# A change to a kernel

A Trainium2 kernel in raw Bass. Each change is traced through the code before it is run; then its result is given, and at the end why.

## The inputs

From the reference program:

~~~python
D_MODEL = 1024
BATCH = 1
SEQ = 512
DEPTH = 2
N_EVEN = (DEPTH + 1) // 2
N_ODD = DEPTH // 2
ALPHA = (2 * DEPTH) ** 0.25
BETA = (8 * DEPTH) ** -0.25
LN_EPS = 1e-5
SC_WIDTH = D_MODEL
SC_KERNEL = 3
SSM_INNER = D_MODEL
SSM_HEADDIM = 64
SSM_HEADS = SSM_INNER // SSM_HEADDIM
SSM_GROUPS = 2
SSM_STATE = 128
SSM_CONV = 4
SSM_CHUNK = 128
SSM_XBC = SSM_INNER + 2 * SSM_GROUPS * SSM_STATE
MIX0_IN = 3 * SC_WIDTH + SSM_INNER + SSM_XBC + SSM_HEADS
MIX0_OUT = SC_WIDTH + SSM_INNER
FOX_HEADS = 16
FOX_HEADDIM = D_MODEL // FOX_HEADS
FOX_WIDTH = FOX_HEADS * FOX_HEADDIM
FOX_IN = 3 * FOX_WIDTH + FOX_HEADS
FOX_BLOCK = 128
D_FF = 2816
FFN_KERNEL = 3
DEPTH_2 = 1
HEAD_DIM = 64
DIFF_HEADS = 8
DIFF_VDIM = 2 * HEAD_DIM
NSA_HEADS = 16
NSA_GROUPS = 4
NSA_HPG = NSA_HEADS // NSA_GROUPS
CMP_BLOCK = 32
CMP_STRIDE = 16
CMP_HIDDEN = 256
SEL_BLOCK = 64
SEL_TOP = 16
WINDOW = 512
FORCED_SCORE = 1e4
D_FF_2 = 4 * D_MODEL
ROPE_THETA = 10000.0
EPS = 1e-6
Q_BLOCK = 128
def setup_inputs(seed=0):
    out = dict(first_inputs(seed))
    for name, value in second_inputs(seed + 1).items():
        if name != "x":
            out[name + "_2"] = value
    return out
def setup_inputs(seed=0):
    import zlib
    import numpy as np
    out = dict(_drawn_inputs(seed))
    spreads = {}
    factors = {'ssm_conv_b': 5.913,
     'ssm_d': 2.97,
     'ssm_norm_g': 8.0,
     'ffn_conv_b': 8.0,
     'ln_mix_g_2': 3.545,
     'diff_q_norm_g_2': 6.493,
     'diff_k_norm_g_2': 6.451,
     'diff_lambda_q1_2': 7.604,
     'diff_lambda_k1_2': 6.443,
     'diff_lambda_q2_2': 3.028,
     'diff_subln_g_2': 7.355,
     'nsa_q_norm_g_2': 8.0,
     'nsa_k_norm_g_2': 8.0,
     'cmp_pos_k_2': 8.0,
     'cmp_pos_v_2': 3.751,
     'ln_mlp_g_2': 3.297}
    for name, (base, spread) in spreads.items():
        noise = np.random.default_rng([zlib.crc32(name.encode()), seed]).standard_normal(out[name].shape)
        drawn = base * np.exp(spread * noise) if base else spread * noise
        out[name] = __import__('jax').numpy.asarray(drawn.astype(out[name].dtype))
    for name, factor in factors.items():
        out[name] = (out[name] * factor).astype(out[name].dtype)
    return out
~~~

## The kernel

This version passes the check below. Parts that the changes do not touch are left out, as marked.

~~~python
import math
from collections import namedtuple
from contextlib import ExitStack
import numpy as np
import concourse.bass as bass
from concourse import mybir
F32, F32R, BF16 = mybir.dt.float32, mybir.dt.float32r, mybir.dt.bfloat16
ALU = mybir.AluOpType
ACT = mybir.ActivationFunctionType
AX = mybir.AxisListType.X
P = 128
SEQ, DM = 512, 1024
NC_ = SEQ // P
KT = DM // P
# ... lines 15 to 17 left out
HEADS, HD = 16, 64
# ... lines 19 to 21 left out
FT = DFF // P
# ... lines 23 to 26 left out
NSA_G = 4
# ... lines 28 to 31 left out
def build(nc, A, out):
# ... lines 33 to 66 left out
    PCOL = place("PCOL", [P, 608])
# ... lines 68 to 72 left out
    EPS = place("EPS", [P, 2])
# ... lines 74 to 76 left out
    LAM = place("LAM", [P, 8])
# ... lines 78 to 82 left out
    DEC = place("DEC", [P, 3, 64], at=gt_at)
# ... lines 84 to 91 left out
        return place(name, shape, dt, at=arena + int(kb * 1024))
    PS = ctx.enter_context(nc.psum_tensor("PS", [P, 8, 512], F32))
    C_SC, C_SSM, C_SSMB, C_NG, C_MG2, C_ML2, C_SUB = 0, 24, 72, 84, 92, 100, 108
    C_LMG, C_LMB, C_LFG, C_LFB = 128, 144, 160, 176
    C_FW, C_FB = 256, 520
# ... lines 97 to 106 left out
    def lo(dve, b, U, i, u):
# ... lines 108 to 120 left out
    def unit_fm(pe, b, U, i, u, o, ah, al, tile_ready=None):
# ... lines 122 to 155 left out
    def unit_pair(pe, b, banks, tile_ready, ah=XH, al=XL, early=None):
# ... lines 157 to 167 left out
    def unit_tm(pe, b, U, i, u, banks, k0, before=None, tile_ready=None):
# ... lines 169 to 238 left out
    def ring_step(fn, e, name, i, u):
        U, bodies = size[name]
        if name == final and isinstance(i, int) and U * i + u + 2 >= U * bodies:
            return
        fn(e, first[name], U, i, u)
    def loop(e, name, body, peel=0, peel_last=False):
# ... lines 245 to 248 left out
        if cut > peel:
            with e.Fori(peel, cut) as i:
# ... lines 251 to 257 stand in the diff
        passed[key] = passed.get(key, 0) + 1
        e.drain().then_inc(stage_end, 1)
        if not wait:
            return
        e.wait_ge(stage_end, 4 * passed[key])
# ... lines 263 to 424 left out
        return turn(norm_s, ev=1, cent=cent, sq=KT, ssq=4, var=1, std=1, dg=1, bc=1, tmp=KT, hi=KT, xl=KT)
# ... lines 426 to 428 left out
    def fold_pe(pe, bank, tile, ready, done, n=2):
# ... lines 430 to 458 left out
    def evac_act(act, s, bank, nth, scale=FOLD):
# ... lines 460 to 542 left out
        return (name, turn(tail_s, bank=6))
    def bank_ready(tail):
        name, s = tail
        def wait(e, m):
# ... lines 547 to 559 left out
    def kmajor_pe(pe, name, ah, al, behind=None, tail=None, fresh=True, arrives=None):
# ... lines 561 to 582 left out
    def split_only(fn, e, name):
        def body(i):
            for u in range(size[name][0]):
                ring_step(fn, e, name, i, u)
        loop(e, name, body)
# ... lines 588 to 629 left out
    def ffn_up_dve(dve, l, s):
# ... lines 631 to 633 left out
        def body(i):
            for u in range(4):
# ... lines 636 to 644 left out
                bias = PCOL[:, ds(C_FB + l * 44 + (u % 2) * FT + j, 1)]
# ... lines 646 to 828 left out
    N_GATE, N_Z, N_OUT = 24, 8, 8
# ... lines 830 to 834 left out
    def mixer_unit_pe(pe, n):
# ... lines 836 to 849 left out
        else:
            half, i = divmod(n - N_GATE - N_Z, 4)
# ... lines 852 to 954 left out
    def mixer_act(act):
        for n in range(N_GATE + N_Z + N_OUT):
# ... lines 957 to 970 left out
            if 9 <= n < 25 and n % 2 == 1:
# ... lines 972 to 975 left out
                for hh in range(2):
                    for c in range(NC_):
                        col = c * 16 + 2 * k + hh
                        last = act.activation(EM[:, hh, c * P:(c + 1) * P], PS[:, 3 + hh, c * P:(c + 1) * P], ACT.Exp,
                                              bias=DEC[:, 2, col:col + 1])
# ... lines 981 to 1021 left out
        for hh in range(2):
# ... lines 1023 to 1038 left out
    def mixer_dve(dve):
        dve.memset(CHP[:, 0:2], 0.0)
        dve.wait_ge(sd.exps, 1)
        for n in range(N_GATE + N_Z + N_OUT):
# ... lines 1043 to 1085 left out
            if z in (7, 11):
# ... lines 1087 to 1092 left out
                for f in range(4):
                    q = 4 * g + f
                    dve.wait_ge(s.hi, s.at.hi + f + 1)
                    dve.scalar_tensor_tensor(out=YL[:, 8 + q, :], in0=XSF[:, q, :], scalar=PCOL[:, C_NG + q:C_NG + q + 1],
                                             in1=YH[:, 8 + q, :], op0=ALU.mult, op1=ALU.subtract).then_inc(s.xl, 1)
# ... lines 1098 to 1117 left out
                    dve.wait_ge(ga.hi, j)
                dve.tensor_tensor(CY[:, :], CT[:, :], PS[:, 2, :], ALU.mult).then_inc(ga.y, 1)
# ... lines 1120 to 1126 stand in the diff
                    pe.wait_ge(s.left, s.at.left + 4 * (q - 2) + c + 1)
# ... lines 1128 to 1133 stand in the diff
        act.wait_ge(unit_done, first[name] + 4 * q + 4)
        for c in range(NC_):
            act.activation(dst[:, c, 512 * q:512 * q + 512], PS[:, 4 * (q % 2) + c, :], ACT.Copy).then_inc(s.left, 1)
    def tm_act(act, name, s, dst, beside=None):
        for q in range(size[name][1]):
            for u in range(4):
                ring_step(hi, act, name, q, u)
                if beside is not None:
                    beside(act, 4 * q + u)
            tm_copies(act, name, s, dst, q)
    left_s = shared("left", "left")
    def foxqk_pe(pe):
        name, s = "foxqk", fq
        def body(i):
            if at_start(i, 0):
                unit_pair(pe, first[name], (PS[:, 0, :], PS[:, 1, :]), normed(pe, n1))
            else:
                for u in range(2):
                    pe.wait_ge(s.left, s.at.left + 2 * i + u + 1)
                    unit_fm(pe, first[name], 2, i, u, PS[:, u, :], XH, XL)
                    if isinstance(i, int) and u == 0:
                        narrow_turn_pe(pe, nr[1], 4, 16, NCUM).then_inc(fg.f, 1)
# ... lines 1156 to 1164 left out
    OUT = 7
# ... lines 1166 to 1169 left out
        chunk, at = PTAT[b]
# ... lines 1171 to 1174 left out
    def pair_turn(n, per_out=1):
        return turn(pair_s, sc=3 * n, mx=3 * n, ex=3 * n, rw=3 * n, nr=3 * n, tr=5 * n, pa=2 * n,
                    pd=3 * n, pv=n, oa=n // per_out, od=n // per_out)
    def pair_scores_pe(pe, s, t, sub, query, key, bias=None):
        if 3 * t + sub >= 2:
            pe.wait_ge(s.ex, s.at.ex + 3 * t + sub - 1)
        for hh in range(2):
            for k, (qb, c0) in enumerate(SUBS[sub]):
                pe.matmul(pair_score(t, sub, hh, c0 + qb * P, P), IDB[:, :], MROW[:, :],
                          start=k == 0, stop=False, skip_group_check=True)
        for qb, c0 in SUBS[sub]:
            n = (qb + 1) * P
            if bias is not None:
                for hh in range(2):
                    pe.matmul(pair_score(t, sub, hh, c0, n), *bias(t, hh, n), start=False, stop=False,
                              skip_group_check=True)
        for qb, c0 in SUBS[sub]:
            n = (qb + 1) * P
            for hh in range(2):
                last = pe.matmul(pair_score(t, sub, hh, c0, n), query(t, hh, qb), key(t, hh, n), start=False,
                                 stop=True, skip_group_check=True)
        last.then_inc(s.sc, 1)
    COPIED = {2: ("pa", 1), 4: ("pa", 2), 0: ("pd", 1), 1: ("pd", 2), 3: ("pd", 3)}
    def pair_turn_pe(pe, s, t, chunk, Px):
# ... lines 1199 to 1208 left out
        for hh, b, at in CHUNKS[chunk]:
            for qb in range(b, NC_):
                c = at + (qb - b) * P
                last = pe.transpose(PS[:, 4 + j % 3, c:c + P], Px[:, t % 2, hh, POFF[qb] + b * P:POFF[qb] + (b + 1) * P],
                                    IDF[:, :])
        last.then_inc(s.tr, 1)
    def pair_values_pe(pe, s, t, opens, PTx, value):
        pe.wait_ge(s.pa, s.at.pa + 2 * t + 2)
        pe.wait_ge(s.pd, s.at.pd + 3 * t + 3)
        for b in range(NC_):
            for hh in range(2):
# ... lines 1220 to 1230 stand in the diff
                if k % per_out == 0 and o >= 1:
                    pe.wait_ge(s.od, s.at.od + o)
# ... lines 1233 to 1242 stand in the diff
                    pair_turn_pe(pe, s, t - 1, chunk, Px)
    def pair_exps_act(act, s, t, sub, Px, chunks=5):
        i = 3 * t + sub
        act.wait_ge(s.mx, s.at.mx + i + 1)
        if sub == 0 and t >= 2:
            act.wait_ge(s.tr, s.at.tr + chunks * (t - 1))
        for qb, c0 in SUBS[sub]:
            n = (qb + 1) * P
            for hh in range(2):
                col = 8 * (t % 2) + NMCOL[qb] + hh
                last = act.activation(Px[:, t % 2, hh, POFF[qb]:POFF[qb] + n], pair_score(t, sub, hh, c0, n),
                                      ACT.Exp, bias=NM[:, col:col + 1], accum_out=RS[:, col:col + 1])
        last.then_inc(s.ex, 1)
    def pair_copy(e, s, t, chunk, PTx):
        e.wait_ge(s.tr, s.at.tr + 5 * t + chunk + 1)
# ... lines 1258 to 1274 stand in the diff
    def pair_maxima_dve(dve, s, t, sub):
        i = 3 * t + sub
        dve.wait_ge(s.sc, s.at.sc + i + 1)
        for qb, c0 in SUBS[sub]:
            n = (qb + 1) * P
            col = 8 * (t % 2) + NMCOL[qb]
            last = dve.tensor_reduce(NM[:, col:col + 2], PS[:, 2 * (i % 2):2 * (i % 2) + 2, c0:c0 + n], AX, ALU.max, negate=True)
        last.then_inc(s.mx, 1)
    def pair_weights_dve(dve, s, t, sub):
        i = 3 * t + sub
        dve.wait_ge(s.ex, s.at.ex + i + 1)
        if t >= 2:
            dve.wait_ge(s.nr, s.at.nr + i - 5)
# ... lines 1288 to 1295 stand in the diff
                pair_weights_dve(dve, s, t, 0)
            if 1 <= t <= n:
                dve.tensor_copy(*pair_copy(dve, s, t - 1, 0, PTx)).then_inc(s.pd, 1)
            if t < n:
                pair_weights_dve(dve, s, t, 1)
            if 1 <= t <= n:
                dve.tensor_copy(*pair_copy(dve, s, t - 1, 1, PTx)).then_inc(s.pd, 1)
            if t >= 2 and (t - 2) % per_out == per_out - 1:
                o = (t - 2) // per_out
                dve.wait_ge(s.oa, s.at.oa + o + 1)
                output(o).then_inc(s.od, 1)
            if t < n:
                pair_maxima_dve(dve, s, t, 2)
            if 1 <= t <= n:
                dve.tensor_copy(*pair_copy(dve, s, t - 1, 3, PTx)).then_inc(s.pd, 1)
            if t < n:
                pair_weights_dve(dve, s, t, 2)
    def pair_pool(pool, s, n, Px, gate=None):
        for t in range(n):
            for sub in range(3):
                pool.wait_ge(s.rw, s.at.rw + 3 * t + sub + 1)
# ... lines 1317 to 1323 left out
    VT = a_("VT", 32, [P, NC_, DM])
    KTF = a_("KTF", 48, [P, KT, SEQ])
    QT = a_("QT", 64, [P, KT, SEQ])
    PB = a_("PB", 80, [P, 2, 2, 1280])
    PT = a_("PT", 100, [P, 5, SEQ])
    NCUM = a_("NCUM", 110, [HEADS, SEQ])
    NC2 = a_("NC2", 112, [P, SEQ], F32R)
    SEL = a_("SEL", 114, [P, KT, P], F32R)
    ONE16 = a_("ONE16", 118, [HEADS, SEQ])
    fq = turn(left_s, left=2 + 16)
    fv = turn(left_s, left=8)
    fg = sems("fg", "f w ln sp t1")
    fa = pair_turn(KT)
    def foxqk_act(act):
# ... lines 1338 to 1340 left out
        for i in range(4):
            for u in range(2):
                step(i, u)
                act.activation(QT[:, 2 * i + u, :], PS[:, u, :], ACT.Copy, scale=SCALE).then_inc(fq.left, 1)
                if (i, u) == (1, 1):
                    act.wait_ge(fg.w, 1)
                    act.activation(E_, V_, ACT.Abs)
                    act.drain()
                    act.activation(E_, E_, ACT.Exp, scale=-1.0).then_inc(fg.ln, 1)
                elif (i, u) == (2, 1):
                    act.wait_ge(fg.w, 2)
                    act.activation(LN_, W_, ACT.Ln).then_inc(fg.ln, 1)
        with act.Fori(4, 8) as i:
            for u in range(2):
                step(i, u)
                act.activation(KTF[:, ds(2 * i + (u - 8), 1), :], PS[:, u:u + 1, :], ACT.Copy).then_inc(fq.left, 1)
    def foxqk_stage_act(act):
        act.drain().then_inc(fq.left, 2)
        foxqk_act(act)
    def foxqk_stage_dve(dve):
        def body(i):
            for u in range(2):
# ... lines 1363 to 1368 left out
                elif n == 2:
                    dve.wait_ge(fg.f, 1)
# ... lines 1371 to 1374 left out
                    dve.drain().then_inc(fg.w, 1)
                elif n == 4:
                    dve.wait_ge(fg.ln, 1)
                    softplus_dve_b(dve, V_, E_, W_, R_, Q_)
                    dve.drain().then_inc(fg.w, 1)
                elif n == 6:
                    dve.wait_ge(fg.ln, 2)
                    dve.tensor_tensor(DTA, R_, LN_, ALU.add).then_inc(fg.sp, 1)
        loop(dve, "foxqk", body, peel=4)
    def foxv_stage_pe(pe):
        pe.wait_ge(fg.sp, 1)
# ... lines 1386 to 1394 stand in the diff
        dve.wait_ge(fg.t1, 1)
        dve.tensor_tensor_scan(NCUM[:, :], ONE16[:, :], PS[0:16, 5, :], 0.0, ALU.mult, ALU.add)
        dve.drain()
        for r in (0, HD):
            dve.tensor_copy(NC2[r:r + 16, :], NCUM[:, :])
        dve.drain()
        for r in (0, HD):
            dve.tensor_tensor(NC2[r + 32:r + 48, :], NCUM[:, :], NC2[0:16, :], ALU.subtract)
        for r in range(4):
# ... lines 1404 to 1423 stand in the diff
    OL = a_("OL", 16, [P, KT, SEQ], F32R)
    def rope_tables_pool(pool, RAB, TABC, gain, s):
# ... lines 1426 to 1463 left out
    DQF = a_("DQF", 48, [P, KT, SEQ])
    DKF = a_("DKF", 64, [P, KT, SEQ])
# ... lines 1466 to 1470 left out
    PBD = a_("PBD", 88, [P, 2, 2, 1280])
# ... lines 1472 to 1476 left out
    rd = turn(rope_s, tab=2, ss=4, rt=4, rope=16, tr=16, ev=16)
    da = turn(pair_s, sc=24, mx=24, ex=24, rw=24, nr=24, tr=24, pa=16, pd=8, pv=8, oa=8, cb=24)
    bd = first["dq"]
    def dleft_of(e, bank, body):
        e.wait_ge(ld.left, ld.at.left + 4 * body + bank + 1)
    def dturn_pe(pe, tiles, bank):
        for k in tiles:
# ... lines 1484 to 1486 left out
            last.then_inc(rd.tr, 1)
    def dturned_act(act, tiles, bank):
        for k in tiles:
            dst, f, scale = (DQF, k, SCALE) if k < KT else (DKF, k - KT, 1.0)
            act.wait_ge(rd.tr, rd.at.tr + k + 1)
            act.activation(dst[:, f, :], PS[:, bank + f % 4, :], ACT.Copy, scale=scale).then_inc(rd.ev, 1)
    def dproj_pe(pe):
        for n in range(24):
            body, u = divmod(n, 4)
            def before(c):
                if body in (2, 3):
# ... lines 1498 to 1503 stand in the diff
                dleft_of(pe, 3, body - 1)
                pe.wait_ge(rd.rope, rd.at.rope + k + 4)
# ... lines 1506 to 1509 left out
    def dproj_act(act):
        load_table(act, TABD)
        for n in range(24):
            hi(act, bd, 0, 0, n)
            body, u = divmod(n, 4)
            if n == 1:
                act.wait_ge(dl.a, 1)
                act.activation(LAM[:, 3:5], LAM[:, 1:3], ACT.Exp).then_inc(dl.b, 1)
            elif u == 3:
                dst = (TQ, TK, DV)[body // 2]
                for c in range(NC_):
                    act.activation(dst[:, c, 512 * (body % 2):512 * (body % 2) + 512], PS[:, 4 * (body % 2) + c, :],
                                   ACT.Copy).then_inc(ld.left, 1)
            if n in (6, 11, 16, 20):
                k = (6, 11, 16, 20).index(n)
                act.wait_ge(rd.ss, rd.at.ss + k + 1)
                act.activation(TINY[:, 128 + 32 * k:160 + 32 * k], TINY[:, 32 * k:32 * k + 32], ACT.Sqrt,
                               bias=EPS[:, 1:2], scale=1.0 / HD).then_inc(rd.rt, 1)
# ... lines 1528 to 1533 stand in the diff
        return per(T[:, c, 512 * (body % 2):512 * (body % 2) + 512], 8), TINY[:, 8 * h:8 * h + 8], c
    def dss_dve(dve, halves):
        for h in halves:
            t, ss, _ = dhalf(h)
            if h % 4 == 0:
                dleft_of(dve, 3, h // 4)
            head_ss_chunk(dve, t, ss, TMPD)
            if h % 4 == 3:
                dve.drain().then_inc(rd.ss, 1)
    def drope_dve(dve, h):
        t, ss, c = dhalf(h)
        if h % 4 == 0:
            k = h // 4
            dve.wait_ge(rd.rt, rd.at.rt + k + 1)
            dve.reciprocal(TINY[:, 32 * k:32 * k + 32], TINY[:, 128 + 32 * k:160 + 32 * k])
            dve.drain()
        rope_chunk(dve, t, t, 8, RABQ if h < 8 else RABK, c, ss, TMPD)
# ... lines 1551 to 1558 stand in the diff
            if n == 0:
                for k in range(2):
                    dve.tensor_tensor(TINY[:, 64 * k:64 * k + 64], BCP[:, B_LAM + 128 * k:B_LAM + 128 * k + 64],
                                      BCP[:, B_LAM + 128 * k + 64:B_LAM + 128 * k + 128], ALU.mult)
                dve.drain()
                dve.tensor_reduce(LAM[:, 1:3], TINY[:, 0:128].rearrange("p (k d) -> p k d", k=2), AX, ALU.add)
                dve.drain().then_inc(dl.a, 1)
            elif n == 2:
                dve.wait_ge(dl.b, 1)
                dve.tensor_tensor(LAM[:, 0:1], LAM[:, 4:5], LAM[:, 3:4], ALU.subtract)
                dve.drain()
                dve.tensor_scalar(LAM[:, 0:1], LAM[:, 0:1], -LAMBDA_INIT, None, ALU.add)
                dve.drain()
# ... lines 1572 to 1577 stand in the diff
        pool.wait_ge(tabs, 16)
        rope_tables_pool(pool, RABQ, TABD, B_GAIN["dq"], rd.tab)
        rope_tables_pool(pool, RABK, TABD, B_GAIN["dk"], rd.tab)
    DCHUNKS = (((0, 0),), ((1, 0), (3, 384)), ((2, 0),))
    DPAT = {0: (0, 0), 1: (1, 0), 2: (2, 0), 3: (1, 384)}
    def diff_turn_pe(pe, t, chunk):
        if chunk == 0:
            pe.wait_ge(da.cb, da.at.cb + 3 * t + 3)
        for b, at in DCHUNKS[chunk]:
# ... lines 1587 to 1590 left out
        last.then_inc(da.tr, 1)
    def diff_values_pe(pe, t):
        pe.wait_ge(da.pa, da.at.pa + 2 * t + 2)
        pe.wait_ge(da.pd, da.at.pd + t + 1)
        if t:
            pe.wait_ge(da.oa, da.at.oa + t)
        for qb in range(NC_):
            for b in range(qb + 1):
                chunk, at = DPAT[b]
                at += (qb - b) * P
# ... lines 1601 to 1616 stand in the diff
            if t == 1:
                dleft_of(pe, 3, 5)
                pe.wait_ge(rd.rope, rd.at.rope + 16)
                dturn_pe(pe, range(12, 16), 4)
                pe.wait_ge(rd.ev, rd.at.ev + 16)
# ... lines 1622 to 1628 left out
    def diff_copy(e, t, chunk):
        e.wait_ge(da.tr, da.at.tr + 3 * t + chunk + 1)
        if t:
            e.wait_ge(da.pv, da.at.pv + t)
        w = 256 if chunk == 2 else SEQ
# ... lines 1634 to 1641 stand in the diff
            if t >= 2:
                act.wait_ge(da.pv, da.at.pv + t - 1)
                act.activation(OD[:, :, (t - 2) * P:(t - 1) * P],
                               PS[:, OUT, :].rearrange("p (c d) -> p c d", c=NC_), ACT.Copy).then_inc(da.oa, 1)
            if 1 <= t <= KT:
                act.activation(*diff_copy(act, t - 1, 1), ACT.Copy).then_inc(da.pa, 1)
            if t < KT:
                pair_exps_act(act, da, t, 2, PBD, 3)
            if 1 <= t <= KT:
                act.activation(*diff_copy(act, t - 1, 2), ACT.Copy).then_inc(da.pa, 1)
    def diff_combine_dve(dve, t, sub):
        dve.wait_ge(da.nr, da.at.nr + 3 * t + sub + 1)
        for qb, _ in SUBS[sub]:
            col = 8 * (t % 2) + NMCOL[qb]
            p0, p1 = (PBD[:, t % 2, hh, POFF[qb]:POFF[qb] + (qb + 1) * P] for hh in range(2))
            last = dve.scalar_tensor_tensor(out=p0, in0=p0, scalar=RW[:, col:col + 1], in1=p1, op0=ALU.mult, op1=ALU.add)
# ... lines 1658 to 1664 stand in the diff
            if t < KT:
                pair_maxima_dve(dve, da, t, 1)
                pair_weights_dve(dve, da, t, 0)
            if t:
                dve.tensor_copy(*diff_copy(dve, t - 1, 0)).then_inc(da.pd, 1)
# ... lines 1670 to 1675 stand in the diff
    def diff_pool(pool):
        for t in range(KT):
            for sub in range(3):
                pool.wait_ge(da.rw, da.at.rw + 3 * t + sub + 1)
                for qb, _ in SUBS[sub]:
                    col = 8 * (t % 2) + NMCOL[qb] + 1
                    p = PBD[:, t % 2, 1, POFF[qb]:POFF[qb] + (qb + 1) * P]
                    pool.tensor_scalar(p, p, RW[:, col:col + 1], LAM[:, 0:1], ALU.mult, ALU.mult)
                pool.drain().then_inc(da.nr, 1)
    GA, GB, GC = 12, 28, 36
    STEPS2 = 44
# ... lines 1687 to 1692 left out
    QF = a_("QF", 40, [P, KT, SEQ])
    KD = [a_("KSD", 0, [P, NSA_G, SEQ]), a_("KWD", 8, [P, NSA_G, SEQ])]
# ... lines 1695 to 1713 left out
    sl, rq, rk = turn(rope_s, ss=1, rt=1), turn(rope_s, tab=1, ss=2, rt=2, rope=8, tr=8, ev=8), \
        turn(rope_s, tab=2, ss=2, rt=2, rope=8, tr=8, ev=8)
    sl_od = sem("sl_od")
    sp2 = sems("sp2", "tr hi lo")
# ... lines 1718 to 1720 left out
    sgn = sem("sgn")
# ... lines 1722 to 1776 left out
    def cscores_pe(pe, groups):
        for g in groups:
            for k in range(2 * NC_):
                qb, j = divmod(k, 2)
                for r in range(2):
                    half = slice(r * HD, (r + 1) * HD)
# ... lines 1783 to 1785 left out
    def key_turn_pe(pe, b, banks):
        pe.wait_ge(rk.rope, rk.at.rope + NC_ * (b + 1))
        for g in range(NSA_G):
            for c in range(NC_):
                last = pe.transpose(PS[:, banks[g], c * P:(c + 1) * P], flat(keys_twice(b, c)[:, g, :, :]), IDF[:, :])
            last.then_inc(rk.tr, 1)
    def gate2_bank(m):
        return m % 2 if m < 6 else m - 2
    def mix2_unit_pe(pe, n):
        if n < GA or GB <= n < GC:
            body, u = (n // 4, n % 4) if n < GA else (3 + (n - GB) // 4, n % 4)
            bank = BODY[body]
            def before(c):
# ... lines 1799 to 1803 left out
                elif body == 3:
                    pe.wait_ge(rq.ev, rq.at.ev + c + 1)
# ... lines 1806 to 1808 left out
        elif n < GB:
# ... lines 1810 to 1813 left out
            if n == GA:
                pe.wait_ge(sp2.lo, KT)
            unit_fm(pe, b2, 0, 0, n, PS[:, bank, :], *((XH, XL) if gate else (YDH, YDL)))
        else:
            m = n - GC
            if m < 2:
                pe.wait_ge(ca.m, NSA_G)
            elif m < 6:
                pe.wait_ge(sgn, m - 1)
# ... lines 1823 to 1828 stand in the diff
            mix2_unit_pe(pe, n)
            if n == 1:
# ... lines 1831 to 1866 left out
            elif n == 30:
                pe.wait_ge(rq.ev, rq.at.ev + KT)
# ... lines 1869 to 1887 left out
        bank = BODY[body]
# ... lines 1889 to 1893 left out
    def cmp_shift_act(act, n, groups):
        for g in groups:
            half, bank = slice((g % 2) * HD, (g % 2 + 1) * HD), 2 * n + g // 2
# ... lines 1897 to 1910 left out
    def mix2_act(act):
        mix2_dma(act)
        for n in range(STEPS2):
# ... lines 1914 to 1952 left out
            elif n == 18:
                act.wait_ge(cm.ss, 1)
                act.activation(LAM[:, 5:6], LAM[:, 6:7], ACT.Sqrt, bias=EPS[:, 1:2], scale=1.0 / HD).then_inc(cm.rt, 1)
# ... lines 1956 to 1962 left out
            elif n == 21:
                act.wait_ge(cm.kt, 1)
                act.activation(KCF[:, :, :], PS[:, 0, 0:P].rearrange("p (g n) -> p g n", g=NSA_G), ACT.Copy).then_inc(cm.kcf, 1)
# ... lines 1966 to 1971 left out
            elif n in (30, 32):
                for g in range(n - 30, n - 28):
                    act.wait_ge(ca.m, g + 1)
                    act.activation(SC[g], SC[g], ACT.Exp).then_inc(ca.ex, 1)
# ... lines 1976 to 1979 left out
            elif n == 37:
                for g in range(NSA_G):
                    act.wait_ge(ca.tr, g + 1)
                    act.activation(PTC[:, g, :], PS[:, 4 + g, :], ACT.Copy).then_inc(ca.pt, 1)
            elif n == 38:
                keys_act(act, 0, (2, 3, 4, 5))
# ... lines 1986 to 1991 stand in the diff
        if step < NC_:
            head_ss_chunk(dve, head(step), TINY[:, 192 + 8 * step:200 + 8 * step], TMPN)
# ... lines 1994 to 2020 left out
    def keys_ss_dve(dve, b):
        for c in range(NC_):
            head_ss_chunk(dve, per(KN[b][:, c, :], 4), TINY[:, 128 + 32 * b + 4 * c:132 + 32 * b + 4 * c], TMPN)
        dve.drain().then_inc(rk.ss, 1)
    def keys_rope_dve(dve, b, chunks):
        for c in chunks:
            t = per(KN[b][:, c, :], 4)
            rope_chunk(dve, t, keys_twice(b, c), 4, RABKN[b], c, TINY[:, 128 + 32 * b + 4 * c:132 + 32 * b + 4 * c], TMPN)
            dve.drain().then_inc(rk.rope, 1)
# ... lines 2030 to 2087 left out
    def cweights_dve(dve):
        total, inv, scale = (TINY[:, 256 + k * NCH:256 + (k + 1) * NCH] for k in (1, 2, 3))
        dve.wait_ge(ca.ex, NSA_G)
# ... lines 2091 to 2102 left out
    def cscale_dve(dve):
        scale = TINY[:, 256 + 3 * NCH:256 + 4 * NCH]
        for g in range(NSA_G):
            dve.tensor_tensor(SC[g], SC[g], over(scale[:, CN * g:CN * (g + 1)], CN), ALU.mult).then_inc(ca.p, 1)
# ... lines 2107 to 2112 stand in the diff
                dve.tensor_tensor(GD[:, jj, :], GD[:, jj, :], PS[:, 4 + 2 * (jj % 2), :], ALU.mult).then_inc(gd.y, 1)
            if n == 3:
# ... lines 2115 to 2120 left out
            elif 8 <= n <= 11:
                for f in ((0, 1, 2), (3, 4, 5), (6, 7), ())[n - 8]:
                    dve.wait_ge(sp2.hi, f + 1)
                    dve.scalar_tensor_tensor(out=YDL[:, f, :], in0=PS[:, 4 + f % 4, :], scalar=PCOL[:, C_SUB:C_SUB + 1],
                                             in1=YDH[:, f, :], op0=ALU.mult, op1=ALU.subtract).then_inc(sp2.lo, 1)
# ... lines 2126 to 2163 left out
            elif n == 35:
                dve.wait_ge(rk.tab, rk.at.tab + 2)
# ... lines 2166 to 2197 left out
    PN = place("PN", [P, 2, 2, 1280], at=xh_at)
    PTN = place("PTN", [P, 5, SEQ], at=xh_at + 20 * 1024)
    NPAIR = HEADS // 2
    na = pair_turn(2 * NPAIR, 2)
    YNH = a_("YNH", 40, [P, KT, SEQ], F32R)
    YNL = [a_("YNLA", 56, [P, 2, SEQ], F32R), a_("YNLS", 0, [P, NSA_G, SEQ], F32R),
# ... lines 2204 to 2226 stand in the diff
            return GT[:, qb, col:col + 1]
        pair_pool(pool, na, 2 * NPAIR, PN, gate)
# ... lines 2229 to 2231 left out
    mg = sems("mg", "free y hi lo")
    def merge_pe(pe):
        b = first["merge"]
        unit_pair(pe, b, (PS[:, 0, :], PS[:, 1, :]), lambda k: pe.wait_ge(na.od, na.at.od + k + 1), YNH, ynl, em)
# ... lines 2236 to 2249 left out
    def merge_dve(dve):
        early_lo(dve, first["merge"], em)
        for jj in range(KT):
# ... lines 2253 to 2261 left out
            dve.tensor_tensor(MXL[:, jj, :], MT[:, jj % 2, :], MXH[:, jj, :], ALU.subtract).then_inc(mg.lo, 1)
# ... lines 2263 to 2328 left out
    def with_norm(name, ah, al, n, g, b, behind=None, fresh=True, nxt=None):
# ... lines 2330 to 2392 left out
    def residual_act(act, n):
# ... lines 2394 to 2397 left out
        act.activation(OT[:, :, f * P:(f + 1) * P], PS[:, 2 + f % 2, :].rearrange("p (c t) -> p c t", c=NC_),
                       ACT.Copy).then_inc(fin.ev, 1)
# ... lines 2400 to 2434 left out
    def stages(e, kind):
        fns = STAGES[kind]
# ... lines 2437 to 2443 stand in the diff
        (mixer_pe, mixer_act, mixer_dve, None, AHEAD),
        with_norm("out0b", YH[:, 8:16, :], YL[:, 8:16, :], n0, C_LMG, C_LMB, fresh=False,
                  nxt=("up0", e0)),
        (lambda e: ffn_up_pe(e, 0, f0, normed(e, n0), e0),
# ... lines 2448 to 2460 stand in the diff
        (merge_pe, merge_act, merge_dve, None, AHEAD),
        out2_norm(),
        mlp_up("mupa", ua, after=r1, early=eu) + (AHEAD,),
        (lambda e: kmajor_pe(e, "mdna", MH, ML, (ua.relu, ua.at.relu + 2 + 16)), lambda e: split_only(hi, e, "mdna"),
         lambda e: split_only(lo, e, "mdna"), None),
        mlp_up("mupb", ub, add=fin.half, turn_pe=residual_turn_pe, turned_act=residual_act) + (AHEAD,),
        (last_down_pe, lambda e: split_only(hi, e, "mdnb"), last_down_dve, None),
# ... lines 2468 to 2471 left out
    def _(sp):
        x_part(sp, 0, 0, su.xa)
        for name, U, bodies, src in STREAM:
            b = first[name]
            def body(i):
                for u in range(U):
# ... lines 2478 to 2487 left out
                    if not (isinstance(i, int) and b + U * i + u < 2):
                        sp.wait_ge(lo_ready, b + u - 1 + U * i)
                    dst = RAW[:, slot, :].rearrange("p (k c) -> p k c", k=s.shape[1])
                    sp.dma_start(dst, s).then_inc(raw_loaded[slot], 16)
# ... lines 2492 to 2500 left out
        sp.wait_ge(fin.out, NC_)
# ... lines 2502 to 2521 left out
def constants():
    half = HD // 2
# ... lines 2524 to 2537 left out
    for name, value in {**inputs, **constants()}.items():
# ... lines 2539 to 2545 left out
~~~

## The check

Each version is built for the chip and then run in the instruction-level simulator with its race detector on. The run must end, and the outputs must be finite and agree with the reference within bounds. A version can fail by a data race, a semaphore race, a deadlock, NaN or inf, wrong values, a read of memory that it has not written, or a refusal by the build. The simulator fills memory that was never written with NaN and refuses most reads of bytes that still belong to an earlier tile. The race detector takes semaphore waits and drains, with what follows from them, as order. Queue order serves between TensorE's matmuls and transposes, except in the row-tile case below; on another engine it does not order a compute instruction's write after an earlier compute instruction's read, whatever the distance. It also counts as data races, when nothing orders them, two engines on one PSUM bank and 32-partition quadrant, reads included; two matmuls from different row tiles of one tiling mode into one bank and quadrant; and two Pool instructions in which different Q7 cores both read or both write the same 16 partitions, the cores being counted from each operand's start partition. A wait on an engine's compute instruction covers its earlier compute instructions. Most reads of SBUF or PSUM bytes last written under another tensor's name are refused, padding included.

## Change 1, to the kernel above

~~~diff
--- before.py
+++ after.py
@@ -251,7 +251,7 @@
                 body(i)
         if cut < n and cut >= peel:
             body(n - 1)
-    AHEAD = "ahead"
+    AHEAD, ALL = "ahead", "all ahead"
     stage_end = sem("stage_end")
     passed = {}
     def barrier(e, key, wait=True):
@@ -1120,7 +1120,7 @@
             if 0 <= z < KT:
                 dve.wait_ge(zg.silu, z + 1)
                 dve.tensor_tensor(XSF[:, z, :], XSF[:, z, :], ZS[:, z % 2, :], ALU.mult).then_inc(zg.u, 1)
-    def tm_pe(pe, name, s, behind=None, tile_ready=None):
+    def tm_pe(pe, name, s, behind=None, tile_ready=None, ahead_of=None):
         for q in range(size[name][1]):
             def free(c):
                 if q >= 2 or behind == "tm":
@@ -1128,6 +1128,8 @@
                 elif q == 0 and behind == "fm":
                     pe.wait_ge(s.left, s.at.left)
             for u in range(4):
+                if ahead_of is not None:
+                    ahead_of(pe, 4 * q + u)
                 unit_tm(pe, first[name] + 4 * q, 4, 0, u, lambda c: PS[:, 4 * (q % 2) + c, :], 2 * u, free,
                         tile_ready if q == 0 else None)
     def tm_copies(act, name, s, dst, q):
@@ -1220,11 +1222,12 @@
                 last = pe.matmul(PS[64 * hh:64 * hh + 64, OUT, b * P:SEQ], value(t, hh, b), pt_of(PTx, hh, b),
                                  start=opens and b == 0, stop=b == NC_ - 1, skip_group_check=True)
         last.then_inc(s.pv, 1)
-    def pair_pe(pe, s, n, Px, PTx, query, key, value, bias=None, first_values=None, per_out=1):
+    def pair_pe(pe, s, n, Px, PTx, query, key, value, bias=None, first_values=None, per_out=1, begun=0, first_turn=None):
         for t in range(n + 2):
             if t < n:
-                pair_scores_pe(pe, s, t, 0, query, key, bias)
-                pair_scores_pe(pe, s, t, 1, query, key, bias)
+                for sub in range(2):
+                    if t or sub >= begun:
+                        pair_scores_pe(pe, s, t, sub, query, key, bias)
             if t >= 2:
                 k = t - 2
                 o = k // per_out
@@ -1233,10 +1236,12 @@
                 if k % per_out == 0 and first_values is not None:
                     first_values(pe, o)
                 pair_values_pe(pe, s, k, k % per_out == 0 and first_values is None, PTx, value)
+            if t == 1 and first_turn is not None:
+                first_turn(pe)
             if 1 <= t <= n:
                 pair_turn_pe(pe, s, t - 1, 0, Px)
                 pair_turn_pe(pe, s, t - 1, 1, Px)
-            if t < n:
+            if t < n and (t or begun < 3):
                 pair_scores_pe(pe, s, t, 2, query, key, bias)
             if 1 <= t <= n:
                 for chunk in range(2, 5):
@@ -1258,17 +1263,18 @@
         if t:
             e.wait_ge(s.pv, s.at.pv + t)
         return PTx[:, chunk, :], PS[:, 4 + (5 * t + chunk) % 3, :]
-    def pair_act(act, s, n, Px, PTx, output, per_out=1):
+    def pair_act(act, s, n, Px, PTx, output, per_out=1, begun=0):
         for t in range(n + 2):
             if t < n:
-                pair_exps_act(act, s, t, 0, Px)
-                pair_exps_act(act, s, t, 1, Px)
+                for sub in range(2):
+                    if t or sub >= begun:
+                        pair_exps_act(act, s, t, sub, Px)
             if t >= 2 and (t - 2) % per_out == per_out - 1:
                 act.wait_ge(s.pv, s.at.pv + t - 1)
                 output((t - 2) // per_out).then_inc(s.oa, 1)
             if 1 <= t <= n:
                 act.activation(*pair_copy(act, s, t - 1, 2, PTx), ACT.Copy).then_inc(s.pa, 1)
-            if t < n:
+            if t < n and (t or begun < 3):
                 pair_exps_act(act, s, t, 2, Px)
             if 1 <= t <= n:
                 act.activation(*pair_copy(act, s, t - 1, 4, PTx), ACT.Copy).then_inc(s.pa, 1)
@@ -1288,8 +1294,15 @@
         c0, w = ((0, 2), (2, 4), (6, 2))[sub]
         c0 += 8 * (t % 2)
         dve.reciprocal(RW[:, c0:c0 + w], RS[:, c0:c0 + w]).then_inc(s.rw, 1)
-    def pair_dve(dve, s, n, PTx, output, per_out=1):
+    def pair_dve(dve, s, n, PTx, output, per_out=1, begun=0):
         for t in range(n + 2):
+            if t == 0 and begun:
+                if begun == 2:
+                    for sub in range(2):
+                        pair_weights_dve(dve, s, t, sub)
+                    pair_maxima_dve(dve, s, t, 2)
+                    pair_weights_dve(dve, s, t, 2)
+                continue
             if t < n:
                 pair_maxima_dve(dve, s, t, 0)
                 pair_maxima_dve(dve, s, t, 1)
@@ -1386,9 +1399,23 @@
         for c in range(NC_):
             last = pe.transpose(PS[0:16, 5, c * P:(c + 1) * P], DTA[:, c * 16:(c + 1) * 16], IDF[:, :])
         last.then_inc(fg.t1, 1)
-        tm_pe(pe, "foxv", fv, "fm")
+        tm_pe(pe, "foxv", fv, "fm", None, fox_begin_pe)
+    def fox_begin_pe(pe, n):
+        if n == 6:
+            pe.wait_ge(fg.sp, 2)
+            pe.wait_ge(fv.left, fv.at.left + 4)
+            for sub in range(2):
+                pair_scores_pe(pe, fa, 0, sub, *fox_operands)
+        elif n == 7:
+            pair_scores_pe(pe, fa, 0, 2, *fox_operands)
+    def fox_begin_act(act, n):
+        if n == 5:
+            for sub in range(2):
+                pair_exps_act(act, fa, 0, sub, PB)
+        elif n == 6:
+            pair_exps_act(act, fa, 0, 2, PB)
     def foxv_stage_act(act):
-        tm_act(act, "foxv", fv, VT)
+        tm_act(act, "foxv", fv, VT, fox_begin_act)
     def foxv_stage_dve(dve):
         dve.memset(ONE16[:, :], 1.0)
         dve.drain()
@@ -1404,20 +1431,32 @@
             q = slice(32 * r, 32 * r + 32)
             c = 32 * r + r // 2
             dve.tensor_copy(SEL[q, :, :], IDF[q, c:c + 16:2].unsqueeze(2).to_broadcast([32, KT, P]))
-        split_only(lo, dve, "foxv")
+        dve.drain().then_inc(fg.sp, 1)
+        for n in range(8):
+            ring_step(lo, dve, "foxv", n // 4, n % 4)
+            if n == 5:
+                for sub in range(2):
+                    pair_maxima_dve(dve, fa, 0, sub)
+                for sub in range(2):
+                    pair_weights_dve(dve, fa, 0, sub)
+            elif n == 6:
+                pair_maxima_dve(dve, fa, 0, 2)
+                pair_weights_dve(dve, fa, 0, 2)
     def head_rows(pool):
         pool.memset(NC2[:, :].bitcast(F32), 0.0)
+    def lower(hh):
+        return slice(HD * hh, HD * hh + HD)
+    fox_operands = (lambda t, hh, qb: QT[lower(hh), t, qb * P:(qb + 1) * P], lambda t, hh, n: KTF[lower(hh), t, 0:n],
+                    lambda t, hh, n: (SEL[lower(hh), t, :], NC2[lower(hh), 0:n]))
     def fox_pe(pe):
-        def half(hh):
-            return slice(HD * hh, HD * hh + HD)
-        pair_pe(pe, fa, KT, PB, PT, lambda t, hh, qb: QT[half(hh), t, qb * P:(qb + 1) * P],
-                lambda t, hh, n: KTF[half(hh), t, 0:n], lambda t, hh, b: VT[:, b, (2 * t + hh) * HD:(2 * t + hh + 1) * HD],
-                lambda t, hh, n: (SEL[half(hh), t, :], NC2[half(hh), 0:n]))
+        query, key, bias = fox_operands
+        pair_pe(pe, fa, KT, PB, PT, query, key, lambda t, hh, b: VT[:, b, (2 * t + hh) * HD:(2 * t + hh + 1) * HD],
+                bias, begun=3, first_turn=lambda pe: pe.wait_ge(fv.left, fv.at.left + 8))
     def fox_act(act):
-        pair_act(act, fa, KT, PB, PT, lambda o: act.activation(OH[:, o, :], PS[:, OUT, :], ACT.Copy))
+        pair_act(act, fa, KT, PB, PT, lambda o: act.activation(OH[:, o, :], PS[:, OUT, :], ACT.Copy), begun=3)
     def fox_dve(dve):
         pair_dve(dve, fa, KT, PT,
-                 lambda o: dve.tensor_tensor(OL[:, o, :], PS[:, OUT, :], OH[:, o, :], ALU.subtract))
+                 lambda o: dve.tensor_tensor(OL[:, o, :], PS[:, OUT, :], OH[:, o, :], ALU.subtract), begun=3)
     def fox_pool(pool):
         pair_pool(pool, fa, KT, PB)
     OH = a_("OH", 0, [P, KT, SEQ], F32R)
@@ -1498,6 +1537,10 @@
                     dleft_of(pe, c, body - 2)
                 elif body >= 4:
                     pe.wait_ge(rd.ev, rd.at.ev + 4 * (body - 4) + c + 1)
+            if n == 23:
+                pe.wait_ge(rd.ev, rd.at.ev + 10)
+                dleft_of(pe, 3, 4)
+                diff_scores_pe(pe, 0, 0)
             unit_tm(pe, bd, 0, 0, n, lambda c: PS[:, 4 * (body % 2) + c, :], 2 * u, before, normed(pe, r0) if body == 0 else None)
             if n in (13, 17, 21):
                 k = n - 13
@@ -1528,6 +1571,8 @@
             if n in (13, 14, 17, 18, 21, 22):
                 k = 4 * ((n - 13) // 4) + 2 * ((n - 13) % 4)
                 dturned_act(act, (k, k + 1), 4 * ((body + 1) % 2))
+            if n == 22:
+                pair_exps_act(act, da, 0, 0, PBD, 3)
     def dhalf(h):
         body, c = divmod(h, NC_)
         T = TQ if body < 2 else TK
@@ -1551,8 +1596,7 @@
         dve.drain().then_inc(rd.rope, 1)
     DSUMS = {4: (0, 1), 5: (2, 3), 8: (4,), 9: (5,), 10: (6, 7), 12: (8,), 13: (9,), 14: (10,), 15: (11,), 16: (12,),
              17: (13,), 18: (14,), 19: (15,)}
-    DROPES = {6: 0, 7: 1, 8: 2, 9: 3, 11: 4, 12: 5, 13: 6, 14: 7, 16: 8, 17: 9, 18: 10, 19: 11, 20: 12, 21: 13, 22: 14,
-              23: 15}
+    DROPES = {6: 0, 7: 1, 8: 2, 9: 3, 11: 4, 12: 5, 13: 6, 14: 7, 16: 8, 17: 9, 18: 10, 19: 11, 20: 12, 21: 13, 22: 14}
     def dproj_dve(dve):
         for n in range(24):
             lo(dve, bd, 0, 0, n)
@@ -1572,6 +1616,8 @@
             if n == 6:
                 dve.wait_ge(rd.tab, rd.at.tab + 2)
             dss_dve(dve, DSUMS.get(n, ()))
+            if n == 22:
+                pair_maxima_dve(dve, da, 0, 0)
             if n in DROPES:
                 drope_dve(dve, DROPES[n])
     def dproj_pool(pool):
@@ -1601,16 +1647,16 @@
                 last = pe.matmul(PS[:, OUT, qb * P:(qb + 1) * P], PTD[:, chunk, at:at + P], DV[:, b, t * P:(t + 1) * P],
                                  start=b == 0, stop=b == qb)
         last.then_inc(da.pv, 1)
+    def diff_scores_pe(pe, t, sub):
+        pair_scores_pe(pe, da, t, sub, lambda t, hh, qb: DQF[HD * hh:HD * hh + HD, t, qb * P:(qb + 1) * P],
+                       lambda t, hh, n: DKF[HD * hh:HD * hh + HD, t, 0:n])
     def diff_pe(pe):
-        def half(hh):
-            return slice(HD * hh, HD * hh + HD)
-        def scores(t, sub):
-            pair_scores_pe(pe, da, t, sub, lambda t, hh, qb: DQF[half(hh), t, qb * P:(qb + 1) * P],
-                           lambda t, hh, n: DKF[half(hh), t, 0:n])
+        scores = lambda t, sub: diff_scores_pe(pe, t, sub)
         pe.wait_ge(rd.ev, rd.at.ev + 12)
         for t in range(KT + 2):
+            if 1 <= t < KT:
+                scores(t, 0)
             if t < KT:
-                scores(t, 0)
                 scores(t, 1)
             if t >= 2:
                 diff_values_pe(pe, t - 2)
@@ -1634,8 +1680,9 @@
         return PTD[:, chunk, 0:w], PS[:, 4 + chunk, 0:w]
     def diff_act(act):
         for t in range(KT + 2):
+            if 1 <= t < KT:
+                pair_exps_act(act, da, t, 0, PBD, 3)
             if t < KT:
-                pair_exps_act(act, da, t, 0, PBD, 3)
                 pair_exps_act(act, da, t, 1, PBD, 3)
             if t == 1:
                 dturned_act(act, range(12, 16), 4)
@@ -1658,7 +1705,7 @@
         last.then_inc(da.cb, 1)
     def diff_dve(dve):
         for t in range(KT + 1):
-            if t < KT:
+            if 1 <= t < KT:
                 pair_maxima_dve(dve, da, t, 0)
             if t:
                 diff_combine_dve(dve, t - 1, 2)
@@ -1670,6 +1717,8 @@
             if t < KT:
                 pair_weights_dve(dve, da, t, 1)
                 pair_maxima_dve(dve, da, t, 2)
+                if t == 0:
+                    drope_dve(dve, 15)
                 diff_combine_dve(dve, t, 0)
                 diff_combine_dve(dve, t, 1)
                 pair_weights_dve(dve, da, t, 2)
@@ -1823,6 +1872,11 @@
             elif m == 6:
                 pe.wait_ge(ca.pt, NSA_G)
                 pe.wait_ge(rk.ev, rk.at.ev + NSA_G)
+            if n == STEPS2 - 1:
+                pe.wait_ge(sgn, 6)
+                pe.wait_ge(rk.ev, rk.at.ev + 2 * NSA_G)
+                for sub in range(2):
+                    pair_scores_pe(pe, na, 0, sub, nsa_query, nsa_key)
             unit_fm(pe, b2, 0, 0, n, PS[:, gate2_bank(m), :], XH, XL)
     def mix2_pe(pe):
         for n in range(STEPS2):
@@ -1986,6 +2040,7 @@
                 rope_root_act(act, rk, 1, 160, 16)
             elif n == 41:
                 keys_act(act, 1, (2, 3, 6, 7))
+        act.activation(LAM[:, 7:8], EPS[:, 0:1], ACT.Exp)
     def subln_dve(dve, step):
         def head(c):
             return per(OD[:, c, :], 8)
@@ -2107,6 +2162,9 @@
     def mix2_dve(dve):
         for n in range(STEPS2):
             lo(dve, b2, 0, 0, n)
+            if n == STEPS2 - 2:
+                for sub in range(2):
+                    pair_maxima_dve(dve, na, 0, sub)
             jj = (n - GA) // 2 - 1
             if n % 2 == 0 and 0 <= jj < KT:
                 dve.wait_ge(gd.sig, jj + 1)
@@ -2204,23 +2262,22 @@
            a_("YNLW", 8, [P, NSA_G, SEQ], F32R)]
     def ynl(o):
         return YNL[0][:, o, :] if o < 2 else YNL[1 + o % 2][:, o // 2 - 1, :]
+    def nsa_query(t, hh, qb):
+        return QF[HD * hh:HD * hh + HD, t // 2, qb * P:(qb + 1) * P]
+    def nsa_key(t, hh, n):
+        return KD[t % 2][HD * hh:HD * hh + HD, t // 4, 0:n]
     def nsa_pe(pe):
-        def query(t, hh, qb):
-            return QF[HD * hh:HD * hh + HD, t // 2, qb * P:(qb + 1) * P]
-        def key(t, hh, n):
-            return KD[t % 2][HD * hh:HD * hh + HD, t // 4, 0:n]
         def value(t, hh, b):
             return VN[t % 2][:, b, HD * (t // 4):HD * (t // 4 + 1)]
         def compressed(pe, o):
             pe.matmul(PS[:, OUT, :], VBD[:, o // 2, (o % 2) * P:(o % 2 + 1) * P], PTC[:, o // 2, :],
                       start=True, stop=False, skip_group_check=True)
-        pe.wait_ge(rk.ev, rk.at.ev + 2 * NSA_G)
-        pair_pe(pe, na, 2 * NPAIR, PN, PTN, query, key, value, None, compressed, 2)
+        pair_pe(pe, na, 2 * NPAIR, PN, PTN, nsa_query, nsa_key, value, None, compressed, 2, begun=2)
     def nsa_act(act):
         pair_act(act, na, 2 * NPAIR, PN, PTN, lambda o: act.activation(YNH[:, o, :], PS[:, OUT, :], ACT.Copy), 2)
     def nsa_dve(dve):
         pair_dve(dve, na, 2 * NPAIR, PTN,
-                 lambda o: dve.tensor_tensor(ynl(o), PS[:, OUT, :], YNH[:, o, :], ALU.subtract), 2)
+                 lambda o: dve.tensor_tensor(ynl(o), PS[:, OUT, :], YNH[:, o, :], ALU.subtract), 2, 2)
     def nsa_pool(pool):
         def gate(t, hh, qb):
             col = 3 * (2 * (t // 2) + hh) + 1 + t % 2
@@ -2437,7 +2494,7 @@
         for k, fn in enumerate(fns):
             if fn is not None:
                 fn(e)
-            barrier(e, kind, wait=not (kind == "pe" and plan[k][-1] == AHEAD))
+            barrier(e, kind, wait=not (plan[k][-1] == ALL or kind == "pe" and plan[k][-1] == AHEAD))
     plan = [
         (setup_pe, setup_act, setup_dve, setup_pool, AHEAD),
         (xbc_pe, xbc_act, xbc_dve, None, AHEAD),
@@ -2448,13 +2505,13 @@
          lambda e: ffn_up_act(e, 0, f0), lambda e: ffn_up_dve(e, 0, f0), None, AHEAD),
         with_norm("down0", FH, FL, n1, C_LFG, C_LFB, (f0.copied, f0.at.copied + 4 + 2 * FT)),
         (foxqk_pe, foxqk_stage_act, foxqk_stage_dve, head_rows, AHEAD),
-        (foxv_stage_pe, foxv_stage_act, foxv_stage_dve, None),
+        (foxv_stage_pe, foxv_stage_act, foxv_stage_dve, None, ALL),
         (fox_pe, fox_act, fox_dve, fox_pool),
         with_norm("foxout", OH, OL, n2, C_LMG + 8, C_LMB + 8, nxt=("up1", e1)),
         (lambda e: ffn_up_pe(e, 1, f1, normed(e, n2), e1),
          lambda e: ffn_up_act(e, 1, f1), lambda e: ffn_up_dve(e, 1, f1), None, AHEAD),
         down1_norms((f1.copied, f1.at.copied + 4 + 2 * FT)),
-        (dproj_pe, dproj_act, dproj_dve, dproj_pool, AHEAD),
+        (dproj_pe, dproj_act, dproj_dve, dproj_pool, ALL),
         (diff_pe, diff_act, diff_dve, diff_pool, AHEAD),
         (mix2_pe, mix2_act, mix2_dve, mix2_pool, AHEAD),
         (nsa_pe, nsa_act, nsa_dve, nsa_pool, AHEAD),
~~~

### Trace

1. The hunks in order.
- `ALL` is a new plan tag. In `stages`, the barrier wait is skipped for every engine when it is set. It is set for foxv and dproj.
- `tm_pe` gets `ahead_of`. `pair_pe`, `pair_act` and `pair_dve` get `begun`, and `pair_pe` also gets `first_turn`.
- Foxv: PE scores for pair 0 at n=6 and 7, Act exps at n=5 and 6, DVE maxima and weights at n=5 and 6, and a second increment of `fg.sp`. Touched are banks 0-3, PB, NM, RS, RW.
- Fox: t=0 is dropped, and `first_turn` waits for `fv.left` + 8.
- Dproj: scores (0,0) at PE n=23, maxima and exps at n=22, banks 0-1. Rope 15 moves to `diff_dve`.
- Mix2: scores (0,0) and (0,1) of `na` at n=43, maxima at DVE n=42, and a dummy Exp into `LAM[:, 7:8]`.
- Nsa: `begun=2` on PE and DVE, and the `rk.ev` wait moves.

2. What does ring step n wait for? `ring_step` returns in the final stage when `U * i + u + 2 >= U * bodies`, so step n prepares unit n+2. In `dproj_act` the copies at u==3 follow `hi(n)` with no other wait. This fits step n waiting for unit n to finish and then filling its slot. The bodies of `hi` and `lo` are left out. Under this reading a step n on Act or DVE may wait for work that PE issues before unit n+1.

3. Does `stage_end` still count properly? Let foxqk be stage k. Act, DVE and Pool wait for 4k there. Foxv then adds one increment each with no wait, and fox waits for 4(k+2) on all four engines. No engine can give more than k+2 before that wait, so the total needs every one of them. An extra foxv increment from PE before 4k would need Act's foxv splits, and those come after Act's own 4k wait. For dproj and diff, the next wait is at diff's end. PE alone passes it, and its mix2 increment needs splits made after Act and DVE have passed. No wait is met by foreign increments.

4. Foxv PE at n=6: it waits `fg.sp` 2 and `fv.left` + 4. The four q=0 copies give that +4 and free banks 0-3. Since `fv.left` follows fq's 18, all QT and KTF copies are covered too. NC2 and SEL are finished by `dve.drain().then_inc(fg.sp, 1)`. Pool's memset of NC2 precedes DVE's writes by the foxqk barrier. Units 6 and 7 write banks 4-7. Scores sub 0 use banks 0 and 1, sub 1 uses 2 and 3, and sub 2 uses 0 and 1 again after `ex` 1, which itself follows `mx` 1. Both readers of banks 0 and 1 are therefore finished.

5. Is there a cycle in foxv?
- Act n=5 finishes `hi(5)`, then waits `mx` 1 and 2.
- DVE n=5 finishes `lo(5)`, then waits `sc` 1 and 2.
- PE n=6 issues both before unit 6 and waits only for the q=0 copies, which stand before Act n=4, and for `sp`, which is before DVE n=0.
- DVE weights wait for `ex` 1 and 2, which Act gives at n=5.
- PE n=7 needs `ex` 1. Act and DVE n=6 wait for unit 6 and then Act for `mx` 3 and DVE for `sc` 3, both given.
No cycle.

6. The missing barrier after foxv: Pool goes into `pair_pool` and waits for `rw`, which follows `ex` and so the PB writes. PE in fox, t=0, issues nothing because `begun=3`. At t=1, scores i=3 wait `ex` 3 and use banks 2 and 3; i=4 waits `ex` 4 and uses 0 and 1. The first transposes go to banks 4-6 only after `first_turn`, `fv.left` + 8, so the q=1 copies are out and VT is whole. `pair_act` and `pair_dve` skip t=0 entirely. Counts stay 3 per t. A middle trip t=4 and the last t=9 are as before, since only tests for t=0 and t=1 changed.

7. Could a live scratch lie in PB at 80-100? DTA is read by the transposes before `fg.t1`, which DVE waits for before its maxima and so before any exp. VT, KTF, QT, PT and NCUM are disjoint by their printed offsets. E_, V_, W_ and LN_ belong to foxqk, behind Act's and DVE's barrier.

8. Dproj PE at n=23: it waits `rd.ev` 10. Act n=21 turns out tiles 8 and 9 and n=22 tiles 10 and 11, at bank 4*((5+1)%2)=0 plus f%4. So `ev` 10 means banks 0 and 1 are evacuated and DKF[:, 0] is written. DQF[:, 0] was written earlier. Tiles 10 and 11 sit in banks 2 and 3. Unit 23 writes 4-7. `dleft_of(pe, 3, 4)` covers body 4's copies from banks 0-3. Act n=22 evacuates tiles 10 and 11 before it waits for `mx`, and DVE waits for `sc` after `lo(22)`. PE's turn of 10 and 11 needs rope 12, given at DVE n=19. No cycle.

9. Rope 15: it is now in `diff_dve` at t==0, after maxima (0,2). PE gives scores (0,1) after `rd.ev` 12 and (0,2) after `ex` 1 within its t=0, so DVE reaches rope 15. PE's `rd.rope` 16 wait is at t==1. PTD is written only after `da.tr`, which follows that wait. Pool's read of `LAM[:, 0:1]` follows `da.rw`, a later DVE increment.

10. Does PBD at 88-108 overlap RABK or TMPD? Exps now write PBD[:, 0] while ropes 14 and 15 are outstanding. The placements are left out. TK is safe, since the passing version read it at t==1 after PBD writes. For RABK and TMPD the printed lines show no overlap; this stays open.

11. Body 5's copies from banks 4-7 and the removed dproj wait: the turns into bank 4 onward wait `dleft_of(pe, 3, 5)` at t==1, which also completes DV before values at t=2. That closes it.

12. Mix2 at n=43, m=7: gates m<6 use banks 0 and 1, and `sgn` 6 means gates 0-5 are taken. PE at m from 2 to 5 waits for `sgn` m-1. `rk.ev` + 8 frees banks 2 and 3, 6 and 7; Act does that at n==41. Unit 43 writes bank 5. DVE n=42 waits for `sc` immediately after `lo(42)`. A cycle would need the last `keys_rope_dve` or an `sgn` increment to stand later in DVE's n=42; those lines are left out, and nothing printed shows it.

13. `LAM[:, 7:8]`: an earlier DVE use would precede the splits for unit 43, which Act's `hi(43)` follows. The column is inside [P, 8], and EPS column 0 is an initialised constant used elsewhere. PN overlays XH, but its exps remain in nsa after Act's barrier wait.

14. Nsa: PE and DVE skip (0,0) and (0,1). `nsa_act` keeps `begun` 0 and issues both exps, which wait `mx` 1 and 2. DVE then does weights 0 and 1, maxima 2 and weights 2, giving the full three of each. PE scores (0,2) waits `ex` 1. Transposes at t=1 need Pool's nsa work, which follows the barrier, so banks 4 and 5 are drained of gates. Names such as `na` and `fox_operands` are resolved when the stages run.

15. Every printed count, bank and wait agrees. The riskiest new access is the foxv score write into banks 0-3 reading NC2 and SEL, closed by `pe.wait_ge(fg.sp, 2)` and `pe.wait_ge(fv.left, fv.at.left + 4)`. What remains is the unseen placement around PBD (a race) and the unseen DVE order at n=42 (a deadlock). The forecast is a pass.

Verdict before the run: it passes the check (chance of passing: 83 in 100).

### Result

The version passed the check. It also gave the right result on a Trainium2 chip.

## Why change 1 passed

A near version failed with a data race:

~~~text
PsumBankConflict: PSUM bank conflict (core 0): PE WRITE(PS) and the earlier Activation READ(PS) both use PSUM bank 1, partitions 0-31, and nothing orders them: the earlier instruction is Activation instruction #841 and engine PE is only synchronized with Activation instructions through #840.
Prior Instruction I-3113 : ACT Activation wait:S[rope_tr]>=10 out=[dt.float32@DKF_128_set+512:[[4096, 128], [1, 512]]] in=[dt.float32@PS_set+512:[[4096, 128], [1, 512]], 0, 1, 0] func=ActivationFunctionType.Copy  update:S[rope_ev]++1
[cut]
~~~

From that version to this one:

~~~diff
--- before.py
+++ after.py
@@ -1539,8 +1539,7 @@
                     pe.wait_ge(rd.ev, rd.at.ev + 4 * (body - 4) + c + 1)
             if n == 23:
-                pe.wait_ge(rd.ev, rd.at.ev + 9)
+                pe.wait_ge(rd.ev, rd.at.ev + 10)
                 dleft_of(pe, 3, 4)
-                for sub in range(2):
-                    diff_scores_pe(pe, 0, sub)
+                diff_scores_pe(pe, 0, 0)
             unit_tm(pe, bd, 0, 0, n, lambda c: PS[:, 4 * (body % 2) + c, :], 2 * u, before, normed(pe, r0) if body == 0 else None)
             if n in (13, 17, 21):
@@ -1574,6 +1573,5 @@
                 dturned_act(act, (k, k + 1), 4 * ((body + 1) % 2))
             if n == 22:
-                for sub in range(2):
-                    pair_exps_act(act, da, 0, sub, PBD, 3)
+                pair_exps_act(act, da, 0, 0, PBD, 3)
     def dhalf(h):
         body, c = divmod(h, NC_)
@@ -1620,6 +1618,5 @@
             dss_dve(dve, DSUMS.get(n, ()))
             if n == 22:
-                for sub in range(2):
-                    pair_maxima_dve(dve, da, 0, sub)
+                pair_maxima_dve(dve, da, 0, 0)
             if n in DROPES:
                 drope_dve(dve, DROPES[n])
@@ -1660,4 +1657,5 @@
             if 1 <= t < KT:
                 scores(t, 0)
+            if t < KT:
                 scores(t, 1)
             if t >= 2:
@@ -1685,4 +1683,5 @@
             if 1 <= t < KT:
                 pair_exps_act(act, da, t, 0, PBD, 3)
+            if t < KT:
                 pair_exps_act(act, da, t, 1, PBD, 3)
             if t == 1:
@@ -1711,7 +1710,6 @@
             if t:
                 diff_combine_dve(dve, t - 1, 2)
-            if 1 <= t < KT:
+            if t < KT:
                 pair_maxima_dve(dve, da, t, 1)
-            if t < KT:
                 pair_weights_dve(dve, da, t, 0)
             if t:
~~~

The tightest place is the early score write in `dproj_pe` at n == 23. `pair_scores_pe` for sub 0 starts both heads, in banks 0 and 1. Act turns out tiles 8 and 9 from those banks at n == 21: `4 * ((body + 1) % 2)` is 0 for body 5, plus `f % 4`. Tile 9 gives the tenth increment of `rd.ev`, so `pe.wait_ge(rd.ev, rd.at.ev + 10)` orders both reads before the write.

The near version waited for 9, which covers tile 8 only. Its message names that pair: a PE write against Act's read of bank 1 into `DKF`+512 (tile 9), which waits `rope_tr` >= 10, with PE synchronised one instruction short.

It also issued sub 1 at n == 23, into banks 2 and 3, where tiles 10 and 11 are evacuated as increments 11 and 12. By the code that was a second conflict; the printed message does not reach it. Here sub 1 comes in `diff_pe`, behind `pe.wait_ge(rd.ev, rd.at.ev + 12)`.

The rule that two engines may not share a bank and quadrant unordered is in the check's text and on the PSUM page.

The trace in hindsight. The forecast was right. Step 8 decided it: tiles 8 and 9 in banks 0 and 1, tiles 10 and 11 in 2 and 3, `ev` 10 before the scores.

Step 6 is false: "scores i=3 wait `ex` 3" and "i=4 waits `ex` 4". The code waits for `3 * t + sub - 1`, so i=3 waits for `ex` 2 and i=4 for `ex` 3. That is still enough, since i=3 reuses the banks of i=1, whose exps are the second increment.

Steps 2, 10, 12 and 13 rested on left-out lines: the ring bodies, the placement of RABK and TMPD beside PBD, DVE's order at n == 42, and earlier use of `LAM[:, 7:8]`. The pass settles the race and deadlock doubts of 10 and 12 in the simulator.

To carry over. When a PE write to PSUM is moved ahead of a stage, list every bank it opens, find the last evacuation of each, and check that the awaited count includes that evacuation's own increment, or one on a later compute instruction or drain of the same engine, or one that follows from these through another engine's wait, not just the one before it.
